# A change to a kernel

A Trainium2 kernel in raw Bass. Each change is traced through the code before it is run; then its result is given, and at the end why.

## The inputs

From the reference program:

~~~python
D_MODEL = 1024
BATCH = 1
SEQ = 256
DEPTH = 2
N_META = 16
BLOCK = 128
PAD = BLOCK - N_META
MLA_HEADS = 8
MLA_NOPE = 64
MLA_ROPE = 32
MLA_QK = MLA_NOPE + MLA_ROPE
MLA_V = 64
Q_LORA = 384
KV_LORA = 256
ROPE_BASE = 10000.0
FOX_HEADS = 8
FOX_DIM = 64
CONV_WIDTH = 3
D_FF = 4 * D_MODEL
EPS = 1e-6
NEG = -1e30
N_EVEN = (DEPTH + 1) // 2
N_ODD = DEPTH // 2
ATTN_SPLITS = (Q_LORA, KV_LORA, MLA_ROPE, FOX_HEADS * FOX_DIM, FOX_HEADS * FOX_DIM, FOX_HEADS * FOX_DIM, FOX_HEADS)
ATTN_IN = Q_LORA + KV_LORA + MLA_ROPE + 3 * FOX_HEADS * FOX_DIM + FOX_HEADS
MIX_OUT = MLA_HEADS * MLA_V + FOX_HEADS * FOX_DIM
N_MIXERS = 2
N_ATTN_LAYERS = (DEPTH + 1) // 2
N_MLSTM_LAYERS = DEPTH // 2
DA_HEADS = 8
DA_HEAD_DIM = 64
DA_V_DIM = 2 * DA_HEAD_DIM
DA_PROJ = 3 * DA_HEADS * 2 * DA_HEAD_DIM
Q_BLOCK = 128
REL_BUCKETS = 32
REL_MAX_DIST = 128
ML_HEADS = 4
ML_V_DIM = D_MODEL // ML_HEADS
ML_QK_DIM = ML_V_DIM // 2
ML_CHUNK = 64
CONV_WIDTH_2 = 4
D_FF_2 = 4 * D_MODEL
def setup_inputs(seed=0):
    out = dict(first_inputs(seed))
    for name, value in second_inputs(seed + 1).items():
        if name != "x":
            out[name + "_2"] = value
    return out
def setup_inputs(seed=0):
    import zlib
    import numpy as np
    out = dict(_drawn_inputs(seed))
    spreads = {}
    factors = {'g_mix': 3.331,
     'g_mlp': 3.057,
     'g_cq': 8.0,
     'g_ckv': 8.0,
     'g_q_mla': 8.0,
     'g_k_mla': 8.0,
     'g_q_fox': 8.0,
     'g_k_fox': 8.0,
     'b_forget': 64.0,
     'attn_lambda_q1_2': 200.0,
     'attn_lambda_k1_2': 3.395,
     'attn_lambda_q2_2': 23.208,
     'mlstm_norm_2': 13.216,
     'mlstm_b_i_2': 200.0,
     'mlstm_conv_b_2': 200.0,
     'mlstm_head_norm_2': 128.321,
     'rel_bias_2': 4.664,
     'attn_norm_2': 8.0,
     'attn_lambda_k2_2': 8.0,
     'attn_subln_2': 8.0,
     'mlp_norm_2': 8.0,
     'mlstm_conv_w_2': 4.613}
    for name, (base, spread) in spreads.items():
        noise = np.random.default_rng([zlib.crc32(name.encode()), seed]).standard_normal(out[name].shape)
        drawn = base * np.exp(spread * noise) if base else spread * noise
        out[name] = __import__('jax').numpy.asarray(drawn.astype(out[name].dtype))
    for name, factor in factors.items():
        out[name] = (out[name] * factor).astype(out[name].dtype)
    return out
~~~

## The kernel

This version passes the check below. Parts that the changes do not touch are left out, as marked.

~~~python
from contextlib import ExitStack
import concourse.bass as bass
from concourse import mybir
F32 = mybir.dt.float32
F32R = mybir.dt.float32r
ALU = mybir.AluOpType
ACT = mybir.ActivationFunctionType
P = 128
D = 1024
KB = D // P
N_META, SEQ = 16, 256
T = N_META + SEQ
HALO = N_META - 2
# ... lines 14 to 21 left out
HEADS = 8
NOPE, ROPE, QK, DV = 64, 32, 96, 64
Q_LORA, KV_LORA = 384, 256
CQB, CKVB = Q_LORA // P, KV_LORA // P
FOX = 64
# ... lines 27 to 29 left out
S = SEQ
TS = S // P
BUCKETS = 32
ML_HEADS = 4
ML_V = D // ML_HEADS
ML_QK = ML_V // 2
COL_GATES = 3 * D
RAW = 4
RING = 4
PSR = 4
MISC = 4
# ... lines 41 to 50 left out
def shape_constants():
# ... lines 52 to 63 left out
    sel = np.zeros((ML_HEADS, ML_HEADS, P), f)
# ... lines 65 to 75 left out
def plan():
    blocks, groups, base = [], 0, {}
    def add(stage, kind, count, per_group):
        nonlocal groups
        base[stage] = (len(blocks), groups)
        for n in range(count):
            blocks.append((kind, groups + n // per_group, n % per_group))
        groups += -(-count // per_group)
# ... lines 84 to 94 left out
    add("c_out", "std", KB, 2)
    add("up1", "std", FB, 2)
    add("dn1", "std", FB, 2)
    add("d_in", "std", 3 * KB, 2)
# ... lines 99 to 107 stand in the diff
    return blocks, base
VEC_A = [("g_mix", 16, P), ("g_mlp", 16, P), ("g_cq", CQB, P), ("g_ckv", CKVB, P), ("conv_w", 24, P),
         ("g_q_mla", 1, QK), ("g_k_mla", 1, QK), ("g_q_fox", 1, FOX), ("g_k_fox", 1, FOX), ("b_forget", 1, HEADS)]
VEC_B = [("attn_norm_2", 8, P), ("attn_subln_2", 1, P), ("mlstm_norm_2", 8, P), ("mlstm_conv_w_2", 32, P),
         ("mlstm_conv_b_2", 8, P), ("mlstm_head_norm_2", 8, P), ("mlp_norm_2", 16, P), ("final_norm_2", 8, P),
         ("mlstm_b_i_2", 1, ML_HEADS), ("mlstm_b_f_2", 1, ML_HEADS)]
def rows_of(vecs):
    at, n = {}, 0
    for name, r, _ in vecs:
        at[name] = n
        n += r
    return at, n
def build(nc, d, out):
    blocks, base = plan()
    n_blocks = len(blocks)
    B = {k: v[0] for k, v in base.items()}
    G = {k: v[1] for k, v in base.items()}
# ... lines 125 to 130 left out
    O, total = {}, 0
    for name, n in counts:
        O[name] = total
# ... lines 134 to 136 left out
    FULL, HALOED, LAST = (0, T), (HALO, T - HALO), (N_META, S)
# ... lines 138 to 143 left out
    with ExitStack() as ctx:
        def sb(name, shape, dt=F32, at=ctx):
            return at.enter_context(nc.sbuf_tensor(name, shape, dt))
        def sem(name):
            return ctx.enter_context(nc.semaphore(name))
        PS = ctx.enter_context(nc.psum_tensor("PS", [P, 8, 512], F32))
# ... lines 150 to 153 left out
        x2, y2 = sb("x2", [P, KB * 2 * T], F32R), sb("y2", [P, KB * 2 * T], F32R)
        xh, xl, yh, yl = (x2, 0), (x2, T), (y2, 0), (y2, T)
        ident, ones = sb("ident", [P, P]), sb("ones", [P, P])
        vrow_a, vrow_b = sb("vrow_a", [na, P]), sb("vrow_b", [nb, P])
        vec_a, vec_b = sb("vec_a", [P, na]), sb("vec_b", [P, nb])
        eps = sb("eps", [P, 2])
        lnv, rstd, rstd2 = sb("lnv", [P, T]), sb("rstd", [P, T]), sb("rstd2", [P, T])
        sq, acc = sb("sq", [P, 2, T]), sb("acc", [P, T])
        act_r, act_s = sb("act_r", [P, 2, T]), sb("act_s", [P, 2, T])
# ... lines 163 to 202 left out
        with ExitStack() as s:
            mz = sb("mz", [P, 3 * KB * S], F32, s)
            mqk, mt1 = sb("mqk", [P, KB * S], F32, s), sb("mt1", [P, KB * S], F32, s)
            mvt = sb("mvt", [P, TS, D], F32, s)
            mgate = sb("mgate", [ML_HEADS, 10, S], F32, s)
            sel = sb("sel", [ML_HEADS, ML_HEADS * P], F32, s)
            m_u = sb("m_u", [P, TS, ML_HEADS], F32, s)
            m_e, m_p = sb("m_e", [P, 2, TS, S], F32, s), sb("m_p", [P, 2, TS, S], F32, s)
            m_h, m_sq = sb("m_h", [P, 2, 2, S], F32, s), sb("m_sq", [P, 2, S], F32, s)
            m_em, m_d, m_rs = sb("m_em", [P, 2, S], F32, s), sb("m_d", [P, 2, S], F32, s), sb("m_rs", [P, 2, S], F32, s)
        raw_ready = [sem(f"raw_ready{i}") for i in range(RAW)]
        names = """w_hi w_lo w_used psum_read const_in vec_in x_in lam_in_s rel_in rel_out mask_in hankel_in sel_in
            relu_done dn_scaled out_h cs_ready const_set pool_set pro_t pro_ev h_ready x_hi x_ready sq_ready acc_ready norm_mm norm_ln norm_read rstd_ready
            y_hi y_ready hid_hi hid_sq hid_ready dve_step out_n out_t out_left out_right out_sent
            c_hi c_lo c_sq c_sum c_row c_ln gq_set fg_abs fg_ln fg_rows fg_sent
# ... lines 218 to 224 stand in the diff
        block = ctx.enter_context(nc.Block())
        def std(ap):
            return ap.rearrange("p (k c) -> p k c", k=KB)
# ... lines 228 to 251 left out
        def at(buf, n, tok):
            if isinstance(buf, tuple):
                return buf[0][:, bass.ds(n * (2 * T) + (buf[1] + tok[0]), tok[1])]
            return buf[:, bass.ds(n * T + tok[0], tok[1])]
        def hid(buf, n, count):
            return buf[0][:, bass.ds(n * (2 * count) + buf[1] * count, count)]
        def both(buf, k, tok):
            return buf[0].rearrange("p (k a t) -> p k a t", k=KB, a=2)[:, k, :, tok[0]:tok[0] + tok[1]]
        def both_hid(n, count):
            return hid2[:, n * 2 * count:(n + 1) * 2 * count].rearrange("p (a t) -> p a t", a=2)
        def zb(buf, n):
            return buf[:, bass.ds(n * S, S)]
# ... lines 264 to 268 left out
        def vb(name, k=0, lo=0, hi=P):
            return vec_b[lo:hi, row_b[name] + k:row_b[name] + k + 1]
        def f32(ap):
            return ap.bitcast(F32)
        def kpn(w):
            return w.rearrange("(k p) n -> p k n", p=P)
        def bank(stage, o):
            return (O[stage] + o + 1) % PSR
        def a_bank(o):
# ... lines 278 to 287 stand in the diff
        T_BANK, A_O_BANK, SIDE = 5, 6, 7
        FOX_J = (0, 1, 2, 3, 7, 8, 9, 10)
        LATENT = {13: 4, 15: 2, 16: 3, 17: 0, 18: 1}
        LATENT_SQ = (act_r[:, 0, :], act_r[:, 1, :], act_s[:, 0, :], act_s[:, 1, :], tmp[:, 0, :])
# ... lines 292 to 294 left out
        MAP_BANK = ((0, 1), (2, 5))
        D_FLIP_AT = (4, 7)
# ... lines 297 to 313 left out
        def _(sp):
            def load(g, src, i=0, width=2 * P, kbs=KB):
                if g >= RAW:
                    sp.wait_ge(w_lo, i + (last_block[g - RAW] + 1))
                dst = raw[g % RAW][:, 0:kbs * width].rearrange("p (k c) -> p k c", k=kbs)
                sp.dma_start(dst, src).then_inc(raw_ready[g % RAW], 16)
            def linear(stage, w, cols):
                for n, c in enumerate(cols):
                    load(G[stage] + n, kpn(w)[:, :, c:c + 2 * P])
            def mlp(m):
                with sp.Fori(0, FB // 8) as i:
                    for jj in range(4):
                        load(G[f"up{m}"] + jj, kpn(UPW[m])[:, :, bass.ds(i * D + jj * 2 * P, 2 * P)], i * 8)
                with sp.Fori(0, 2) as i:
                    for jj in range(8):
# ... lines 329 to 338 stand in the diff
            sp.dma_start(vrow_a[:, :], d["v_rows_a"]).then_inc(Z["vec_in"], 16)
            sp.dma_start(vrow_b[:, :], d["v_rows_b"]).then_inc(Z["vec_in"], 16)
            half = HEADS * FOX // 2
# ... lines 342 to 352 left out
            linear("c_in", d["w_in_conv"][0], [*range(D, 3 * D, 2 * P), *range(0, D, 2 * P)])
            linear("c_out", d["w_out_conv"][0], range(0, D, 2 * P))
            mlp(1)
            thirds("d_in", d["attn_w_in_2"][0])
# ... lines 357 to 365 stand in the diff
                sp.wait_ge(Z["out_left"], a + 1)
                sp.wait_ge(Z["out_right"], a + 1)
                sp.dma_start(out[0, a * P:(a + 1) * P, :], x_tok[:, a, :]).then_inc(Z["out_sent"], 16)
            sp.wait_ge(Z["out_sent"], 16 * TS)
        @block.scalar
        def _(act):
            A = nc.scalar.activation
            def split_hi(b, i=0, per=8):
                if b >= n_blocks:
                    return
                g = blocks[b][1]
                act.wait_ge(raw_ready[g % RAW], i * (16 * (per // 2 // RAW)) + 16 * (g // RAW + 1))
                if b >= RING:
                    act.wait_ge(w_used, i * per + (b - RING + 1))
                A(part_view(whi, b), raw_view(b), ACT.Copy).then_inc(w_hi, 1)
# ... lines 381 to 386 left out
            def norm(n, tok):
                rms(n, rstd, D, tok[1], Z["rstd_ready"], n + 1)
# ... lines 389 to 401 left out
            def out_proj(stage, n, tok):
                for j in range(KB):
                    if j < KB - 1:
                        split_hi(B[stage] + j + RING)
                    residual(n, j, tok, (psum_read, O[stage] + j + 1) if n == 1 else (Z["out_h"], KB * (n // 2 - 1) + j + 1))
                split_hi(B[stage] + KB - 1 + RING)
# ... lines 408 to 598 left out
            for n in range(N_D + 7):
# ... lines 600 to 618 left out
                if hd is not None:
                    act.wait_ge(Z["d_res"], hd + 1)
                    A(at(yh, hd, LAST), d_o[:, hd % 2, :], ACT.Copy).then_inc(Z["y_hi"], 1)
            out_proj("d_out", 5, LAST)
            mlp(2, LAST)
            act.wait_ge(w_used, B["m_in"])
            act.dma_start(sel[:, :], d["c_sel"]).then_inc(Z["sel_in"], 16)
            norm(6, LAST)
            def log_sum(t, x, done, n):
                A(t, x, ACT.Abs).then_inc(done, 1)
                act.wait_ge(done, n + 1)
                A(t, t, ACT.Exp, scale=-1.0).then_inc(done, 1)
                act.wait_ge(done, n + 2)
# ... lines 632 to 695 stand in the diff
            for a in range(TS):
                act.wait_ge(Z["out_t"], 2 * a + 1)
                A(x_tok[:, a, 0:512], PS[:, 2 * a, :], ACT.Copy).then_inc(Z["out_left"], 1)
        @block.vector
        def _(dve):
            V = nc.vector
            steps = [0]
            def step(ins):
                steps[0] += 1
                ins.then_inc(Z["dve_step"], 1)
                dve.wait_ge(Z["dve_step"], steps[0])
            def mul(o, a, b):
                return V.tensor_tensor(o, a, b, ALU.mult)
            def stt(o, a, s, b, op0, op1):
                return V.scalar_tensor_tensor(out=o, in0=a, scalar=s, in1=b, op0=op0, op1=op1)
# ... lines 711 to 717 left out
            def norm(n, tok, squared=False):
                dve.wait_ge(Z["rstd_ready"], n + 1)
                refine(n, rstd, D, tok[1])
                if squared:
                    step(mul(rstd2[:, 0:tok[1]], rstd[:, 0:tok[1]], rstd[:, 0:tok[1]]))
            def split_lo(b, i=0, per=8):
                if b >= n_blocks:
                    return
                dve.wait_ge(w_hi, i * per + (b + 1))
                V.tensor_tensor(part_view(wlo, b), raw_view(b), f32(part_view(whi, b)), ALU.subtract).then_inc(w_lo, 1)
# ... lines 728 to 736 left out
            def out_proj(stage, n, tok):
# ... lines 738 to 993 left out
                    V.tensor_tensor(at(yl, bl, FULL), PS[:, SIDE, 0:T], f32(at(yh, bl, FULL)), ALU.subtract).then_inc(Z["y_ready"], 1)
# ... lines 995 to 1036 left out
                    V.tensor_tensor(at(yl, f, LAST), cs[:, f % 2, :], f32(at(yh, f, LAST)), ALU.subtract).then_inc(Z["y_ready"], 1)
# ... lines 1038 to 1061 left out
            def d_max(n):
# ... lines 1063 to 1067 left out
                for m in range(2):
                    ins = V.tensor_tensor_reduce(out=d_sm[:, n % 2, m, 0:w], in0=PS[:, MAP_BANK[m][n % 2], 0:w],
# ... lines 1070 to 1085 left out
            for n in range(N_D + 8):
                if n < N_D:
                    d_max(n)
                if n >= 7 and (n - 7) % TS == 0 and (n - 7) // TS < HEADS:
                    hd = (n - 7) // TS
                    dve.wait_ge(Z["d_rs"], hd + 1)
                    if hd >= 2:
                        dve.wait_ge(Z["y_ready"], 16 + hd - 1)
# ... lines 1094 to 1097 left out
                if n >= 9 and (n - 9) % TS == 0 and (n - 9) // TS < HEADS:
                    hd = (n - 9) // TS
                    dve.wait_ge(Z["y_hi"], 16 + hd + 1)
                    V.tensor_tensor(at(yl, hd, LAST), d_o[:, hd % 2, :], f32(at(yh, hd, LAST)), ALU.subtract).then_inc(Z["y_ready"], 1)
            out_proj("d_out", 5, LAST)
# ... lines 1103 to 1134 stand in the diff
                    step(V.memset(mgate[:, 8, :], 0.0))
                    step(V.tensor_tensor_scan(mgate[:, 4, :], mgate[:, 3, :], mgate[:, 8, :], 0.0, ALU.add, ALU.add))
                    step(V.tensor_tensor(mgate[:, 5, :], mgate[:, 0, :], mgate[:, 4, :], ALU.subtract))
                    step(V.tensor_tensor_scan(mgate[:, 6, :], mgate[:, 5, :], mgate[:, 5, :], 0.0, ALU.max, ALU.max))
# ... lines 1139 to 1205 stand in the diff
            dve.wait_ge(Z["sq_ready"], 9 * KB)
            for k in range(KB):
                stt(at(h, k, LAST), at(h, k, LAST), gain(8, k), rstd[:, 0:S], ALU.mult, ALU.mult).then_inc(Z["out_n"], 1)
            for a in range(TS):
                dve.wait_ge(Z["out_t"], 2 * a + 2)
                V.tensor_copy(x_tok[:, a, 512:D], PS[:, 2 * a + 1, :]).then_inc(Z["out_right"], 1)
        @block.gpsimd
        def _(pool):
            Gp = nc.gpsimd
            def sums(n, count, loop=False):
                if n >= 1:
                    pool.wait_ge(Z["norm_mm"], n - 1 + 1)
                Gp.memset(acc[:, 0:count], 0.0).then_inc(Z["acc_ready"], 1)
                def add(k, i=0):
                    pool.wait_ge(Z["sq_ready"], i * 4 + (8 * n + k + 1))
                    pool.wait_ge(Z["acc_ready"], i * 4 + (9 * n + k + 1))
                    Gp.tensor_tensor(acc[:, 0:count], acc[:, 0:count], sq[:, k % 2, 0:count], ALU.add).then_inc(Z["acc_ready"], 1)
# ... lines 1223 to 1259 left out
            Gp.memset(a_pT[:, :, :], 0.0).then_inc(Z["pool_set"], 1)
            pool.wait_ge(Z["pool_set"], 8)
            Gp.memset(a_st[:, :, :], 1.0).then_inc(Z["pool_set"], 1)
            pool.wait_ge(Z["pool_set"], 9)
            Gp.memset(rope[0:NOPE, :], 1.0).then_inc(Z["pool_set"], 1)
# ... lines 1265 to 1268 left out
            for f in range(KB):
                pool.wait_ge(Z["cc_acc"], f + 1)
                Gp.tensor_tensor(cy[:, f, :], cy[:, f, :], rstd[:, 2:2 + S], ALU.mult).then_inc(Z["cc_y"], 1)
            for m in (1, 2, 3):
                sums(2 * m + 1, S)
                squares(m, S)
# ... lines 1275 to 1303 stand in the diff
            mm = nc.tensor.matmul
            def product(b, k, cols, xs_hi, xs_lo, dst, first, last):
                whi_b, wlo_b = cols(whi[b % RING], k), cols(wlo[b % RING], k)
# ... lines 1307 to 1309 left out
            def paired(b, k, xs_hi, xs_both, dst, first, last):
                mm(dst.rearrange("p (a t) -> p a t", a=2), std_cols(whi[b % RING], k), xs_both, start=first, stop=False)
                return mm(dst[:, S:2 * S], std_cols(wlo[b % RING], k), xs_hi, start=False, stop=last)
            def std_cols(buf, k):
                return std(buf[:, :])[:, k, :]
            def free_bank(stage, o, i=0):
                if O[stage] + o >= PSR:
                    pe.wait_ge(psum_read, i + (O[stage] + o - PSR + 1))
            def linear(stage, j, xhi, xlo, tok, ready=None, i=0, o=None, pair=False):
# ... lines 1319 to 1332 left out
            def x_blocks(n):
                return Z["x_ready"], [(k, 8 * n + k + 1) for k in range(KB)]
            def norm(n, count, src=None):
                idx = n
                if n == 1:
                    pe.wait_ge(Z["hln"], HEADS + N_MLA)
                pe.wait_ge(Z["acc_ready"], 9 * n + 9)
                if idx >= 1:
                    pe.wait_ge(Z["norm_read"], idx)
                mm(PS[:, MISC, 0:count], ones[:, :], acc[:, 0:count], start=True, stop=True).then_inc(Z["norm_mm"], 1)
            def out_proj(stage, mixer, tok):
# ... lines 1344 to 1625 left out
            for n in range(N_D + 4):
# ... lines 1627 to 1632 left out
                if n >= 5 and (n - 5) % TS == 0:
# ... lines 1634 to 1636 left out
                        pe.wait_ge(Z["d_ln"], hd)
                    else:
                        pe.wait_ge(Z["norm_read"], 4 + 1)
# ... lines 1640 to 1714 stand in the diff
            for a in range(TS):
                for f in range(KB):
                    pe.wait_ge(Z["out_n"], f + 1)
# ... lines 1718 to 1754 left out
~~~

## The check

Each version is built for the chip and then run in the instruction-level simulator with its race detector on. The run must end, and the outputs must be finite and agree with the reference within bounds. A version can fail by a data race, a semaphore race, a deadlock, NaN or inf, wrong values, a read of memory that it has not written, or a refusal by the build. The simulator fills memory that was never written with NaN and refuses most reads of bytes that still belong to an earlier tile.

## Change 1, to the kernel above

~~~diff
--- before.py
+++ after.py
@@ -99,9 +99,9 @@
     add("d_out", "std", KB, 2)
     add("up2", "std", FB, 2)
     add("dn2", "std", FB, 2)
-    add("m_in", "std", 2 * KB, 2)
+    add("m_in", "std", 4, 2)
     add("m_gate", "gate", 1, 1)
-    add("m_v", "std", KB, 2)
+    add("m_rest", "std", 20, 2)
     add("m_out", "std", KB, 2)
     add("up3", "std", FB, 2)
     add("dn3", "std", FB, 2)
@@ -218,7 +218,7 @@
             hsq_ready hss hln hrs hnorm vt_t vt_ev
             a_s a_max a_exp a_t a_pt a_o a_half a_on a_ot cc_w0 cc_acc cc_y
             d_flip d_vt d_bias d_vtok d_hi d_lo d_s d_max d_exp d_prob d_t d_pt d_o d_osq d_ss d_ln d_rs d_res lam_dot lam_exp lam_done
-            mq_conv mq_conv_odd mq_odd_step mq_log mq_arg mq_exp mq_done ms_log ms_arg m_vt m_vtok mg_abs mg_ln mg_rows mg_t mg_u
+            ms_done mq_conv mq_conv_odd mq_odd_step mq_log mq_arg mq_exp mq_done ms_log ms_arg m_vt m_vtok mg_abs mg_ln mg_rows mg_t mg_u
             m_bc m_arg m_w m_mask m_s m_pr m_nd m_em m_abs m_dmax m_rden m_hn m_hsq m_ss m_ln m_rs m_out""".split()
         Z = {n: sem(n) for n in names}
         w_hi, w_lo, w_used, psum_read = Z["w_hi"], Z["w_lo"], Z["w_used"], Z["psum_read"]
@@ -278,10 +278,16 @@
             return (o + 1) % PSR if o < A_LEAD or o >= O["a_om"] else (o + 1) % 2
         N_A = 2 * HEADS * NT
         N_D = HEADS * TS
-        M_GATE = 2 * KB
         M_BLOCKS = 3 * KB + 1
-        CONV_AT = {1 + 5 * f // 2: f for f in range(KB)}
-        LOG_AT = KB + 3
+        M_TAIL = 4
+        M_GATE = 4
+        M_Z = (0, 1, 4, 5, None, 16, 17, 8, 9, 2, 3, 18, 19, 10, 11, 6, 7, 20, 21, 12, 13, 22, 23, 14, 15)
+        QK_AT = (0, 2, 3, 1, 9, 10, 15, 16)
+        QK_POOL = (3, 5, 7)
+        QK_LOG = (2, 4, 5, 6, 10, 13, 16, 19)
+        O_AT = (7, 8, 13, 14, 19, 20, 23, 24)
+        V_AT = (7, 13, 19, 23)
+        S_AT = (7, 13, 19, 22)
         og = mz[:, KB * S:2 * KB * S]
         N_PRO = 3
         A_LEAD = 13
@@ -329,10 +335,10 @@
                         ng, kc = jj // 4, jj % 4
                         w = kpn(DNW[m][kc * D:(kc + 1) * D, :])
                         load(G[f"dn{m}"] + jj, w[:, :, bass.ds(i * (4 * P) + ng * 2 * P, 2 * P)], i * 16)
-            def thirds(stage, w, step=1):
-                with sp.Fori(0, 3 // step + step // 2) as i:
+            def thirds(stage, w):
+                with sp.Fori(0, 3) as i:
                     for jj in range(4):
-                        load(G[stage] + jj, kpn(w)[:, :, bass.ds(i * step * D + jj * 2 * P, 2 * P)], i * 8)
+                        load(G[stage] + jj, kpn(w)[:, :, bass.ds(i * D + jj * 2 * P, 2 * P)], i * 8)
             wa = d["w_in_attn"][0]
             sp.dma_start(x_tok[:, :, :], d["x"][0].rearrange("(a p) n -> p a n", p=P)).then_inc(Z["x_in"], 16)
             sp.dma_start(meta_tok[:, :], d["meta_tokens"]).then_inc(Z["x_in"], 16)
@@ -357,9 +363,11 @@
             linear("d_out", d["attn_w_out_2"][0], range(0, D, 2 * P))
             mlp(2)
             wm = d["mlstm_w_in_2"][0]
-            thirds("m_in", wm, 2)
-            load(G["m_gate"], kpn(wm)[:, :, COL_GATES:COL_GATES + 2 * ML_HEADS], width=2 * ML_HEADS)
-            linear("m_v", wm, range(D, 2 * D, 2 * P))
+            for n, z in enumerate(M_Z[0:M_GATE:2] + M_Z[M_GATE + 1::2]):
+                if n == 2:
+                    load(G["m_gate"], kpn(wm)[:, :, COL_GATES:COL_GATES + 2 * ML_HEADS], width=2 * ML_HEADS)
+                c = z * P + (0 if z < KB else D if z < 2 * KB else -D)
+                load(G["m_in"] + n if n < 2 else G["m_rest"] + n - 2, kpn(wm)[:, :, c:c + 2 * P])
             linear("m_out", d["mlstm_w_out_2"][0], range(0, D, 2 * P))
             mlp(3)
             for a in range(TS):
@@ -632,64 +640,75 @@
                 A(t, t, ACT.Ln, bias=1.0).then_inc(done, 1)
             def gate_exp(f):
                 act.wait_ge(Z["ms_arg"], f + 1)
-                A(zb(og, f), zb(og, f), ACT.Exp)
-            for j in range(M_BLOCKS):
-                split_hi(B["m_in"] + j + RING)
-                if j - 3 in CONV_AT:
-                    f = CONV_AT[j - 3]
-                    act.wait_ge(Z["mq_arg"], f + 1)
-                    A(zb(mt1, f), zb(mt1, f), ACT.Exp).then_inc(Z["mq_exp"], 1)
-                if j - 1 in CONV_AT:
-                    f = CONV_AT[j - 1]
-                    act.wait_ge(Z[("mq_conv", "mq_conv_odd")[f % 2]], f // 2 + 1)
-                    log_sum(act_s[:, f % 2, 0:S], zb(mqk, f), Z["mq_log"], 3 * f)
-                if 0 <= j - LOG_AT - 2 < KB:
-                    gate_exp(j - LOG_AT - 2)
-                if 0 <= j - LOG_AT < KB:
-                    f = j - LOG_AT
-                    act.wait_ge(psum_read, O["m_in"] + KB + f + 1)
-                    log_sum(act_r[:, f % 2, 0:S], zb(og, f), Z["ms_log"], 3 * f)
-                if j == M_GATE + 1:
-                    act.wait_ge(Z["mg_abs"], 1)
-                    A(mgate[:, 2, :], mgate[:, 2, :], ACT.Exp, scale=-1.0).then_inc(Z["mg_ln"], 1)
-                    act.wait_ge(Z["mg_ln"], 1)
-                    A(mgate[:, 2, :], mgate[:, 2, :], ACT.Ln, bias=1.0).then_inc(Z["mg_ln"], 1)
-            for half in range(2):
-                act.wait_ge(Z["m_vt"], half + 1)
-                A(mvt[:, :, half * 512:(half + 1) * 512], PS[:, 6 - 2 * half:8 - 2 * half, :], ACT.Copy).then_inc(Z["m_vtok"], 1)
-            def m_weights(hd):
-                for j in range(TS):
-                    act.wait_ge(Z["m_arg"], TS * hd + j + 1)
-                    A(m_e[:, hd % 2, j, j * P:S], m_e[:, hd % 2, j, j * P:S], ACT.Exp).then_inc(Z["m_w"], 1)
-            for n in range(-1, ML_HEADS + 3):
-                if n + 1 < ML_HEADS:
-                    m_weights(n + 1)
-                hd = n - 1
-                if 0 <= hd < ML_HEADS:
+                A(zb(og, f), zb(og, f), ACT.Exp).then_inc(Z["ms_done"], 1)
+            for j in range(M_BLOCKS + M_TAIL):
+                if j - 1 in V_AT:
+                    hd = V_AT.index(j - 1)
+                    act.wait_ge(Z["m_vt"], hd + 1)
+                    A(mvt[:, :, hd * ML_V:(hd + 1) * ML_V], PS[:, 7, :].rearrange("p (a c) -> p a c", a=TS), ACT.Copy)\
+                        .then_inc(Z["m_vtok"], 1)
+                if j - 1 in S_AT:
+                    hd = S_AT.index(j - 1)
+                    act.wait_ge(Z["m_bc"], hd + 1)
+                    A(m_em[:, hd % 2, :], PS[:, 5, S:2 * S], ACT.Copy, scale=-1.0).then_inc(Z["m_em"], 1)
+                    for t in range(TS):
+                        act.wait_ge(Z["m_arg"], TS * hd + t + 1)
+                        A(m_e[:, hd % 2, t, t * P:S], m_e[:, hd % 2, t, t * P:S], ACT.Exp).then_inc(Z["m_w"], 1)
+                if j - 3 in S_AT:
+                    hd = S_AT.index(j - 3)
                     r = hd % 2
                     act.wait_ge(Z["m_nd"], 2 * hd + 1)
-                    A(m_d[:, r, :], PS[:, 4 + r, 0:S], ACT.Abs).then_inc(Z["m_abs"], 1)
+                    A(m_d[:, r, :], PS[:, MISC, 0:S], ACT.Abs).then_inc(Z["m_abs"], 1)
                     act.wait_ge(Z["m_abs"], 2 * hd + 1)
                     A(m_d[:, r, :], m_d[:, r, :], ACT.Ln, bias=eps[:, 1:2]).then_inc(Z["m_abs"], 1)
-                if 0 <= n < ML_HEADS:
-                    act.wait_ge(Z["m_bc"], n + 1)
-                    A(m_em[:, n % 2, :], PS[:, n % 2, S:2 * S], ACT.Copy, scale=-1.0).then_inc(Z["m_em"], 1)
-                if 0 <= hd < ML_HEADS:
                     act.wait_ge(Z["m_dmax"], hd + 1)
                     A(m_d[:, r, :], m_d[:, r, :], ACT.Exp, scale=-1.0).then_inc(Z["m_rden"], 1)
                     act.wait_ge(Z["m_hn"], hd + 1)
                     if hd >= 1:
                         act.wait_ge(Z["m_ss"], hd)
                     A(m_sq[:, :, :], m_h[:, r, :, :], ACT.Square).then_inc(Z["m_hsq"], 1)
+                if j - 5 in S_AT:
+                    hd = S_AT.index(j - 5)
+                    r = hd % 2
                     act.wait_ge(Z["m_ss"], hd + 1)
-                    A(m_rs[:, r, :], PS[:, 4 + r, S:2 * S], ACT.Ln, bias=eps[:, 0:1], scale=1.0 / ML_V).then_inc(Z["m_ln"], 1)
+                    A(m_rs[:, r, :], PS[:, MISC, S:2 * S], ACT.Ln, bias=eps[:, 0:1], scale=1.0 / ML_V).then_inc(Z["m_ln"], 1)
                     act.wait_ge(Z["m_ln"], hd + 1)
                     A(m_rs[:, r, :], m_rs[:, r, :], ACT.Exp, scale=-0.5).then_inc(Z["m_rs"], 1)
-                hd = n - 2
-                if 0 <= hd < ML_HEADS:
+                if j - 6 in S_AT:
+                    hd = S_AT.index(j - 6)
                     act.wait_ge(Z["m_out"], hd + 1)
                     yv = y2.rearrange("p (k a t) -> p k a t", k=KB, a=2)[:, 2 * hd:2 * hd + 2, 0, N_META:T]
                     A(yv, m_h[:, hd % 2, :, :], ACT.Copy).then_inc(Z["y_hi"], 1)
+                if j == M_GATE + 1:
+                    act.wait_ge(Z["mg_abs"], 1)
+                    A(mgate[:, 2, :], mgate[:, 2, :], ACT.Exp, scale=-1.0).then_inc(Z["mg_ln"], 1)
+                    act.wait_ge(Z["mg_ln"], 1)
+                    A(mgate[:, 2, :], mgate[:, 2, :], ACT.Ln, bias=1.0).then_inc(Z["mg_ln"], 1)
+                if j in QK_LOG:
+                    c = QK_LOG.index(j)
+                    f = M_Z[QK_AT[c]]
+                    if c in QK_POOL:
+                        act.wait_ge(Z["mq_conv_odd"], QK_POOL.index(c) + 1)
+                    else:
+                        act.wait_ge(Z["mq_conv"], c + 1 - (c > 3) - (c > 5))
+                    if c >= 2:
+                        act.wait_ge(Z["mq_arg"], c - 1)
+                    log_sum(act_s[:, c % 2, 0:S], zb(mqk, f), Z["mq_log"], 3 * c)
+                if j - 2 in QK_LOG:
+                    c = QK_LOG.index(j - 2)
+                    f = M_Z[QK_AT[c]]
+                    act.wait_ge(Z["mq_arg"], c + 1)
+                    A(zb(mt1, f), zb(mt1, f), ACT.Exp).then_inc(Z["mq_exp"], 1)
+                if j - 2 in O_AT:
+                    gate_exp(O_AT.index(j - 2))
+                if j < M_BLOCKS:
+                    split_hi(B["m_in"] + j + RING)
+                if j in O_AT:
+                    f = O_AT.index(j)
+                    act.wait_ge(psum_read, O["m_in"] + j + 1)
+                    if f >= 2:
+                        act.wait_ge(Z["ms_arg"], f - 1)
+                    log_sum(act_r[:, f % 2, 0:S], zb(og, f), Z["ms_log"], 3 * f)
             out_proj("m_out", 7, LAST)
             mlp(3, LAST)
             norm(8, LAST)
@@ -1103,32 +1122,66 @@
             mlp(2, LAST)
             norm(6, LAST)
             dve.wait_ge(w_used, B["m_in"])
-            for j in range(M_BLOCKS):
-                dve.wait_ge(w_used, B["m_in"] + j + 1)
-                if j == M_GATE:
-                    gp = PS[:, bank("m_in", j), 0:S]
-                    mul(mgate[:, 0, :], gp[0:ML_HEADS, :], rstd[0:ML_HEADS, 0:S])
-                    mul(mgate[:, 1, :], gp[32:32 + ML_HEADS, :], rstd[32:32 + ML_HEADS, 0:S]).then_inc(psum_read, 1)
-                else:
-                    mul(zb(mz, j - (j > M_GATE)), PS[:, bank("m_in", j), 0:S], rstd[:, 0:S]).then_inc(psum_read, 1)
-                split_lo(B["m_in"] + j + RING)
-                if j in CONV_AT and CONV_AT[j] % 2 == 0:
-                    f = CONV_AT[j]
-                    acc_f, z_f = mqk[:, f * S:(f + 1) * S], mz[:, f * S:(f + 1) * S]
-                    dve.wait_ge(psum_read, O["m_in"] + f + 1)
-                    step(V.tensor_scalar(acc_f, z_f, vb("mlstm_conv_w_2", 3 * KB + f), vb("mlstm_conv_b_2", f), ALU.mult, ALU.add))
-                    for back in (1, 2, 3):
-                        ins = stt(acc_f[:, back:], z_f[:, 0:S - back], vb("mlstm_conv_w_2", (3 - back) * KB + f), acc_f[:, back:],
-                                  ALU.mult, ALU.add)
-                        if back < 3:
-                            step(ins)
-                        else:
-                            ins.then_inc(Z["mq_conv"], 1)
-                if j == M_GATE:
-                    dve.wait_ge(psum_read, O["m_in"] + j + 1)
-                    V.tensor_scalar(mgate[:, 0, :], mgate[:, 0, :], vb("mlstm_b_i_2", 0, 0, ML_HEADS), None, ALU.add)
-                    step(V.tensor_scalar(mgate[:, 1, :], mgate[:, 1, :], vb("mlstm_b_f_2", 0, 0, ML_HEADS), None, ALU.add))
-                    stt(mgate[:, 2, :], mgate[:, 1, :], -1.0, mgate[:, 1, :], ALU.mult, ALU.max).then_inc(Z["mg_abs"], 1)
+            def m_args(hd):
+                dve.wait_ge(Z["m_bc"], hd + 1)
+                for j in range(TS):
+                    V.tensor_scalar(m_e[:, hd % 2, j, j * P:S], PS[:, 5, j * P:S], m_u[:, j, hd:hd + 1], 0.0, ALU.add, ALU.min)\
+                        .then_inc(Z["m_arg"], 1)
+            def m_products(hd):
+                r = hd % 2
+                if hd >= 2:
+                    dve.wait_ge(Z["m_nd"], 2 * hd - 2)
+                for j in range(TS):
+                    dve.wait_ge(Z["m_s"], TS * (hd + 1))
+                    dve.wait_ge(Z["m_mask"], TS * hd + j + 1)
+                    stt(m_p[:, r, j, j * P:S], PS[:, 6, j * S + j * P:(j + 1) * S], float(ML_QK) ** -0.5, m_e[:, r, j, j * P:S],
+                        ALU.mult, ALU.mult).then_inc(Z["m_pr"], 1)
+            for j in range(M_BLOCKS + M_TAIL):
+                if j == M_GATE + 4:
+                    dve.wait_ge(Z["mg_t"], 1)
+                    V.tensor_copy(m_u[:, :, :].rearrange("p a c -> p (a c)"), PS[:, MISC, 0:TS * ML_HEADS]).then_inc(Z["mg_u"], 1)
+                    dve.wait_ge(Z["mg_u"], 1)
+                if j - 1 in S_AT:
+                    m_args(S_AT.index(j - 1))
+                if j - 2 in S_AT:
+                    m_products(S_AT.index(j - 2))
+                if j - 3 in S_AT:
+                    hd = S_AT.index(j - 3)
+                    r = hd % 2
+                    dve.wait_ge(Z["m_abs"], 2 * hd + 2)
+                    dve.wait_ge(Z["m_em"], hd + 1)
+                    V.tensor_tensor(m_d[:, r, :], m_d[:, r, :], m_em[:, r, :], ALU.max).then_inc(Z["m_dmax"], 1)
+                    dve.wait_ge(Z["m_rden"], hd + 1)
+                    dve.wait_ge(Z["m_nd"], 2 * hd + 2)
+                    if hd >= 2:
+                        dve.wait_ge(Z["y_ready"], 24 + hd - 1)
+                    mul(m_h[:, r, :, :], PS[:, 7, :].rearrange("p (a t) -> p a t", a=2),
+                        m_d[:, r, :].unsqueeze(1).broadcast_to((P, 2, S))).then_inc(Z["m_hn"], 1)
+                if j - 5 in S_AT:
+                    hd = S_AT.index(j - 5)
+                    r = hd % 2
+                    dve.wait_ge(Z["m_rs"], hd + 1)
+                    dve.wait_ge(Z["m_hsq"], hd + 1)
+                    for a in range(2):
+                        ins = stt(m_h[:, r, a, :], m_h[:, r, a, :], vb("mlstm_head_norm_2", 2 * hd + a), m_rs[:, r, :], ALU.mult, ALU.mult)
+                    step(ins)
+                    dve.wait_ge(Z["ms_done"], 2 * hd + 2)
+                    gate = og[:, 2 * hd * S:(2 * hd + 2) * S].rearrange("p (a t) -> p a t", a=2)
+                    mul(m_h[:, r, :, :], m_h[:, r, :, :], gate).then_inc(Z["m_out"], 1)
+                if j - 6 in S_AT:
+                    hd = S_AT.index(j - 6)
+                    dve.wait_ge(Z["y_hi"], 24 + hd + 1)
+                    yv = [y2.rearrange("p (k a t) -> p k a t", k=KB, a=2)[:, 2 * hd:2 * hd + 2, a, N_META:T] for a in (1, 0)]
+                    V.tensor_tensor(yv[0], m_h[:, hd % 2, :, :], f32(yv[1]), ALU.subtract).then_inc(Z["y_ready"], 1)
+                if j - 1 in QK_LOG:
+                    c = QK_LOG.index(j - 1)
+                    f = M_Z[QK_AT[c]]
+                    dve.wait_ge(Z["mq_log"], 3 * c + 3)
+                    stt(zb(mt1, f), zb(mqk, f), 0.0, act_s[:, c % 2, 0:S], ALU.min, ALU.subtract).then_inc(Z["mq_arg"], 1)
+                if j - 1 in O_AT:
+                    f = O_AT.index(j - 1)
+                    dve.wait_ge(Z["ms_log"], 3 * f + 3)
+                    stt(zb(og, f), zb(og, f), 0.0, act_r[:, f % 2, 0:S], ALU.min, ALU.subtract).then_inc(Z["ms_arg"], 1)
                 if j == M_GATE + 2:
                     dve.wait_ge(Z["mg_ln"], 2)
                     step(stt(mgate[:, 3, :], mgate[:, 1, :], 0.0, mgate[:, 2, :], ALU.min, ALU.subtract))
@@ -1139,67 +1192,33 @@
                     step(V.tensor_tensor(mgate[:, 7, :], mgate[:, 4, :], mgate[:, 6, :], ALU.add))
                     V.tensor_scalar(mgate[:, 7, :], mgate[:, 7, :], -EXP_MAX, None, ALU.max)
                     V.tensor_scalar(mgate[:, 9, :], mgate[:, 6, :], -1.0, None, ALU.mult).then_inc(Z["mg_rows"], 1)
-                if j - 2 in CONV_AT:
-                    f = CONV_AT[j - 2]
-                    dve.wait_ge(Z["mq_log"], 3 * f + 3)
-                    stt(zb(mt1, f), zb(mqk, f), 0.0, act_s[:, f % 2, 0:S], ALU.min, ALU.subtract).then_inc(Z["mq_arg"], 1)
-                if 0 <= j - LOG_AT - 1 < KB:
-                    f = j - LOG_AT - 1
-                    dve.wait_ge(Z["ms_log"], 3 * f + 3)
-                    stt(zb(og, f), zb(og, f), 0.0, act_r[:, f % 2, 0:S], ALU.min, ALU.subtract).then_inc(Z["ms_arg"], 1)
-                if j == M_GATE + 7:
-                    dve.wait_ge(Z["mg_t"], 1)
-                    V.tensor_copy(m_u[:, :, :].rearrange("p a c -> p (a c)"), PS[:, 5, 0:TS * ML_HEADS]).then_inc(Z["mg_u"], 1)
-            dve.wait_ge(Z["mg_u"], 1)
-            def m_args(hd):
-                r = hd % 2
-                dve.wait_ge(Z["m_bc"], hd + 1)
-                for j in range(TS):
-                    V.tensor_scalar(m_e[:, r, j, j * P:S], PS[:, r, j * P:S], m_u[:, j, hd:hd + 1], 0.0, ALU.add, ALU.min)\
-                        .then_inc(Z["m_arg"], 1)
-            def m_products(hd):
-                r = hd % 2
-                if hd >= 2:
-                    dve.wait_ge(Z["m_nd"], 2 * hd - 2)
-                for j in range(TS):
-                    dve.wait_ge(Z["m_s"], TS * (hd + 1))
-                    dve.wait_ge(Z["m_mask"], TS * hd + j + 1)
-                    stt(m_p[:, r, j, j * P:S], PS[:, 2 + r, j * S + j * P:(j + 1) * S], float(ML_QK) ** -0.5, m_e[:, r, j, j * P:S],
-                        ALU.mult, ALU.mult).then_inc(Z["m_pr"], 1)
-            for n in range(-1, ML_HEADS + 3):
-                if n + 1 < ML_HEADS:
-                    m_args(n + 1)
-                if 0 <= n < ML_HEADS:
-                    m_products(n)
-                hd = n - 1
-                if 0 <= hd < ML_HEADS:
-                    r = hd % 2
-                    dve.wait_ge(Z["m_abs"], 2 * hd + 2)
-                    dve.wait_ge(Z["m_em"], hd + 1)
-                    V.tensor_tensor(m_d[:, r, :], m_d[:, r, :], m_em[:, r, :], ALU.max).then_inc(Z["m_dmax"], 1)
-                if 0 <= n - 3 < ML_HEADS:
-                    lo = n - 3
-                    dve.wait_ge(Z["y_hi"], 24 + lo + 1)
-                    yv = [y2.rearrange("p (k a t) -> p k a t", k=KB, a=2)[:, 2 * lo:2 * lo + 2, a, N_META:T] for a in (1, 0)]
-                    V.tensor_tensor(yv[0], m_h[:, lo % 2, :, :], f32(yv[1]), ALU.subtract).then_inc(Z["y_ready"], 1)
-                if 0 <= hd < ML_HEADS:
-                    dve.wait_ge(Z["m_rden"], hd + 1)
-                    dve.wait_ge(Z["m_nd"], 2 * hd + 2)
-                    if hd >= 2:
-                        dve.wait_ge(Z["y_ready"], 24 + hd - 1)
-                    mul(m_h[:, r, :, :], PS[:, 6 + r, :].rearrange("p (a t) -> p a t", a=2),
-                        m_d[:, r, :].unsqueeze(1).broadcast_to((P, 2, S))).then_inc(Z["m_hn"], 1)
-                hd = n - 2
-                if 0 <= hd < ML_HEADS:
-                    r = hd % 2
-                    dve.wait_ge(Z["m_rs"], hd + 1)
-                    dve.wait_ge(Z["m_hsq"], hd + 1)
-                    for a in range(2):
-                        ins = stt(m_h[:, r, a, :], m_h[:, r, a, :], vb("mlstm_head_norm_2", 2 * hd + a), m_rs[:, r, :], ALU.mult, ALU.mult)
-                    step(ins)
-                    gate = og[:, 2 * hd * S:(2 * hd + 2) * S].rearrange("p (a t) -> p a t", a=2)
-                    mul(m_h[:, r, :, :], m_h[:, r, :, :], gate).then_inc(Z["m_out"], 1)
-                    dve.wait_ge(Z["m_out"], hd + 1)
+                if j >= M_BLOCKS:
+                    continue
+                dve.wait_ge(w_used, B["m_in"] + j + 1)
+                if j == M_GATE:
+                    gp = PS[:, bank("m_in", j), 0:S]
+                    mul(mgate[:, 0, :], gp[0:ML_HEADS, :], rstd[0:ML_HEADS, 0:S])
+                    mul(mgate[:, 1, :], gp[32:32 + ML_HEADS, :], rstd[32:32 + ML_HEADS, 0:S]).then_inc(psum_read, 1)
+                else:
+                    mul(zb(mz, M_Z[j]), PS[:, bank("m_in", j), 0:S], rstd[:, 0:S]).then_inc(psum_read, 1)
+                split_lo(B["m_in"] + j + RING)
+                if j == M_GATE:
+                    dve.wait_ge(psum_read, O["m_in"] + j + 1)
+                    V.tensor_scalar(mgate[:, 0, :], mgate[:, 0, :], vb("mlstm_b_i_2", 0, 0, ML_HEADS), None, ALU.add)
+                    step(V.tensor_scalar(mgate[:, 1, :], mgate[:, 1, :], vb("mlstm_b_f_2", 0, 0, ML_HEADS), None, ALU.add))
+                    stt(mgate[:, 2, :], mgate[:, 1, :], -1.0, mgate[:, 1, :], ALU.mult, ALU.max).then_inc(Z["mg_abs"], 1)
+                if j in QK_AT and QK_AT.index(j) not in QK_POOL:
+                    f = M_Z[j]
+                    acc_f, z_f = zb(mqk, f), zb(mz, f)
+                    dve.wait_ge(psum_read, O["m_in"] + j + 1)
+                    step(V.tensor_scalar(acc_f, z_f, vb("mlstm_conv_w_2", 3 * KB + f), vb("mlstm_conv_b_2", f), ALU.mult, ALU.add))
+                    for back in (1, 2, 3):
+                        ins = stt(acc_f[:, back:], z_f[:, 0:S - back], vb("mlstm_conv_w_2", (3 - back) * KB + f), acc_f[:, back:],
+                                  ALU.mult, ALU.add)
+                        if back < 3:
+                            step(ins)
+                        else:
+                            ins.then_inc(Z["mq_conv"], 1)
             out_proj("m_out", 7, LAST)
             mlp(3, LAST)
             norm(8, LAST)
@@ -1275,29 +1294,33 @@
                 if m < 3:
                     sums(2 * m + 2, S, True)
                 if m == 2:
-                    for f in range(KB + 1):
-                        if f % 2:
-                            acc_f, z_f = mqk[:, f * S:(f + 1) * S], mz[:, f * S:(f + 1) * S]
-                            pool.wait_ge(psum_read, O["m_in"] + f + 1)
+                    for c in range(KB):
+                        if c in (0, 4, 6):
+                            u = (0, 4, 6).index(c)
+                            j = QK_AT[QK_POOL[u]]
+                            f = M_Z[j]
+                            acc_f, z_f = zb(mqk, f), zb(mz, f)
+                            pool.wait_ge(psum_read, O["m_in"] + j + 1)
                             Gp.tensor_scalar(acc_f, z_f, vb("mlstm_conv_w_2", 3 * KB + f), vb("mlstm_conv_b_2", f),
                                              ALU.mult, ALU.add).then_inc(Z["mq_odd_step"], 1)
                             for back in (1, 2, 3):
                                 term = mt1[:, f * S:(f + 1) * S - back]
-                                pool.wait_ge(Z["mq_odd_step"], 6 * (f // 2) + 2 * back - 1)
+                                pool.wait_ge(Z["mq_odd_step"], 6 * u + 2 * back - 1)
                                 Gp.tensor_scalar(term, z_f[:, 0:S - back], vb("mlstm_conv_w_2", (3 - back) * KB + f), None, ALU.mult)\
                                     .then_inc(Z["mq_odd_step"], 1)
-                                pool.wait_ge(Z["mq_odd_step"], 6 * (f // 2) + 2 * back)
+                                pool.wait_ge(Z["mq_odd_step"], 6 * u + 2 * back)
                                 Gp.tensor_tensor(acc_f[:, back:], acc_f[:, back:], term, ALU.add)\
                                     .then_inc(Z["mq_odd_step" if back < 3 else "mq_conv_odd"], 1)
-                        if f >= 1:
-                            pool.wait_ge(Z["mq_exp"], f)
-                            Gp.tensor_tensor(zb(mqk, f - 1), zb(mqk, f - 1), zb(mt1, f - 1), ALU.mult).then_inc(Z["mq_done"], 1)
-                    for hd in range(ML_HEADS):
-                        for j in range(TS):
-                            pool.wait_ge(Z["m_w"], TS * hd + j + 1)
-                            tri = m_e[:, hd % 2, j, j * P:(j + 1) * P]
-                            Gp.affine_select(out=tri, in_=tri, compare_op=ALU.is_ge, fill=0.0, base=0, pattern=[[1, P]],
-                                             channel_multiplier=-1).then_inc(Z["m_mask"], 1)
+                        f = M_Z[QK_AT[c]]
+                        pool.wait_ge(Z["mq_exp"], c + 1)
+                        Gp.tensor_tensor(zb(mqk, f), zb(mqk, f), zb(mt1, f), ALU.mult).then_inc(Z["mq_done"], 1)
+                        if c in (2, 4, 6, 7):
+                            hd = (2, 4, 6, 7).index(c)
+                            for t in range(TS):
+                                pool.wait_ge(Z["m_w"], TS * hd + t + 1)
+                                tri = m_e[:, hd % 2, t, t * P:(t + 1) * P]
+                                Gp.affine_select(out=tri, in_=tri, compare_op=ALU.is_ge, fill=0.0, base=0, pattern=[[1, P]],
+                                                 channel_multiplier=-1).then_inc(Z["m_mask"], 1)
             sums(8, S)
         @block.tensor
         def _(pe):
@@ -1640,75 +1663,91 @@
                     mm(PS[:, MISC, 0:S], ones[:, :], d_sq[:, hd % 2, :], start=True, stop=True).then_inc(Z["d_ss"], 1)
             out_proj("d_out", 2, LAST)
             mlp(2, LAST)
-            for j in range(2 * KB):
-                linear("m_in", j, xh, xl, LAST, x_blocks(6) if j == 0 else None)
-                if j == 1:
-                    norm(6, S)
-            def m_value_tiles(half, bank0):
+            def m_value_tiles(hd):
+                last_v = (6, 12, 18, 22)[hd]
+                pe.wait_ge(psum_read, O["m_in"] + last_v + 1)
+                if hd:
+                    pe.wait_ge(Z["m_hn"], hd)
                 for a in range(TS):
-                    for f in range(KB // 2):
-                        c = (2 * KB + half * (KB // 2) + f) * S + a * P
-                        last = nc.tensor.transpose(PS[:, bank0 + a, f * P:(f + 1) * P], mz[:, c:c + P], ident[:, :])
+                    for f in range(2):
+                        c = (2 * KB + 2 * hd + f) * S + a * P
+                        last = nc.tensor.transpose(PS[:, 7, a * ML_V + f * P:a * ML_V + (f + 1) * P], mz[:, c:c + P], ident[:, :])
                 last.then_inc(Z["m_vt"], 1)
-            for j in range(M_GATE, M_BLOCKS):
-                linear("m_in", j, xh, xl, LAST)
-                if j == M_GATE + 6:
-                    pe.wait_ge(Z["mg_rows"], 1)
-                    for a in range(TS):
-                        last = nc.tensor.transpose(PS[:, 5, a * ML_HEADS:(a + 1) * ML_HEADS], mgate[:, 5, a * P:(a + 1) * P],
-                                                   ident[0:ML_HEADS, 0:ML_HEADS])
-                    last.then_inc(Z["mg_t"], 1)
-                if j == M_GATE + 7:
-                    pe.wait_ge(psum_read, O["m_in"] + M_GATE + 5)
-                    m_value_tiles(0, 6)
-            pe.wait_ge(psum_read, O["m_out"])
-            pe.wait_ge(Z["norm_read"], 6 + 1)
-            pe.wait_ge(Z["mg_u"], 1)
-            m_value_tiles(1, 4)
-            pe.wait_ge(Z["sel_in"], 16)
             def m_scores(hd):
-                r = hd % 2
-                if hd >= 2:
-                    pe.wait_ge(Z["m_arg"], TS * (hd - 1))
-                    pe.wait_ge(Z["m_em"], hd - 1)
+                if hd == 0:
+                    pe.wait_ge(Z["sel_in"], 16)
+                else:
+                    pe.wait_ge(Z["m_arg"], TS * hd)
+                    pe.wait_ge(Z["m_em"], hd)
                 for half, row in ((0, 9), (1, 7)):
-                    last = mm(PS[:, r, half * S:(half + 1) * S], sel[:, hd * P:(hd + 1) * P], mgate[:, row, :], start=True, stop=True)
+                    last = mm(PS[:, 5, half * S:(half + 1) * S], sel[:, hd * P:(hd + 1) * P], mgate[:, row, :], start=True, stop=True)
                 last.then_inc(Z["m_bc"], 1)
-                pe.wait_ge(Z["mq_done"], KB)
-                if hd >= 2:
-                    pe.wait_ge(Z["m_pr"], TS * (hd - 1))
+                pe.wait_ge(Z["mq_done"], (2, 4, 7, 8)[hd])
+                if hd:
+                    pe.wait_ge(Z["m_pr"], TS * hd)
                 for j in range(TS):
-                    mm(PS[:, 2 + r, j * S + j * P:(j + 1) * S], mqk[:, (4 + hd) * S + j * P:(4 + hd) * S + (j + 1) * P],
+                    mm(PS[:, 6, j * S + j * P:(j + 1) * S], mqk[:, (4 + hd) * S + j * P:(4 + hd) * S + (j + 1) * P],
                        mqk[:, hd * S + j * P:(hd + 1) * S], start=True, stop=True).then_inc(Z["m_s"], 1)
             def m_sums(hd):
                 r = hd % 2
-                if hd >= 2:
-                    pe.wait_ge(Z["m_ln"], hd - 1)
-                    pe.wait_ge(Z["m_hn"], hd - 1)
-                pe.wait_ge(Z["m_vtok"], 2)
+                if hd:
+                    pe.wait_ge(Z["m_ln"], hd)
+                    pe.wait_ge(Z["m_hn"], hd)
+                else:
+                    pe.wait_ge(Z["mg_u"], 1)
                 pe.wait_ge(Z["m_pr"], TS * (hd + 1))
                 for j in range(TS):
-                    last = mm(PS[:, 4 + r, j * P:S], ones[:, :], m_p[:, r, j, j * P:S], start=(j == 0), stop=(j == TS - 1))
+                    last = mm(PS[:, MISC, j * P:S], ones[:, :], m_p[:, r, j, j * P:S], start=(j == 0), stop=(j == TS - 1))
                 last.then_inc(Z["m_nd"], 1)
+                pe.wait_ge(Z["m_vtok"], hd + 1)
                 for a in range(2):
                     for j in range(TS):
                         c = (2 * hd + a) * P
-                        last = mm(PS[:, 6 + r, a * S + j * P:(a + 1) * S], mvt[:, j, c:c + P], m_p[:, r, j, j * P:S],
+                        last = mm(PS[:, 7, a * S + j * P:(a + 1) * S], mvt[:, j, c:c + P], m_p[:, r, j, j * P:S],
                                   start=(j == 0), stop=(j == TS - 1))
                 last.then_inc(Z["m_nd"], 1)
-            for n in range(-1, ML_HEADS + 1):
-                if n + 1 < ML_HEADS:
-                    m_scores(n + 1)
-                if 0 <= n < ML_HEADS:
-                    m_sums(n)
-                hd = n - 1
-                if 0 <= hd < ML_HEADS:
-                    pe.wait_ge(Z["m_hsq"], hd + 1)
-                    pe.wait_ge(Z["m_abs"], 2 * hd + 1)
-                    for a in range(2):
-                        last = mm(PS[:, 4 + hd % 2, S:2 * S], ones[:, :], m_sq[:, a, :], start=(a == 0), stop=(a == 1))
-                    last.then_inc(Z["m_ss"], 1)
-            out_proj("m_out", 3, LAST)
+            def m_squares(hd):
+                pe.wait_ge(Z["m_hsq"], hd + 1)
+                pe.wait_ge(Z["m_abs"], 2 * hd + 1)
+                for a in range(2):
+                    last = mm(PS[:, MISC, S:2 * S], ones[:, :], m_sq[:, a, :], start=(a == 0), stop=(a == 1))
+                last.then_inc(Z["m_ss"], 1)
+            def m_out(j, ks):
+                b = B["m_out"] + j
+                if ks[0] == 0:
+                    free_bank("m_out", j)
+                    pe.wait_ge(w_lo, b + 1)
+                for k in ks:
+                    pe.wait_ge(Z["y_ready"], 24 + k // 2 + 1)
+                    last = paired(b, k, at(yh, k, LAST), both(yh, k, LAST), PS[:, bank("m_out", j), :], k == 0, k == KB - 1)
+                if ks[-1] == KB - 1:
+                    last.then_inc(w_used, 1)
+            for j in range(M_BLOCKS + M_TAIL):
+                if j < M_BLOCKS:
+                    linear("m_in", j, xh, xl, LAST, x_blocks(6) if j == 0 else None)
+                else:
+                    m_out(j - M_BLOCKS, range(6))
+                if j == 1:
+                    norm(6, S)
+                if j == M_GATE + 3:
+                    pe.wait_ge(Z["mg_rows"], 1)
+                    pe.wait_ge(Z["norm_read"], 7)
+                    for a in range(TS):
+                        last = nc.tensor.transpose(PS[:, MISC, a * ML_HEADS:(a + 1) * ML_HEADS], mgate[:, 5, a * P:(a + 1) * P],
+                                                   ident[0:ML_HEADS, 0:ML_HEADS])
+                    last.then_inc(Z["mg_t"], 1)
+                if j - 4 in S_AT:
+                    m_squares(S_AT.index(j - 4))
+                if j - 2 in S_AT:
+                    m_sums(S_AT.index(j - 2))
+                if j in V_AT:
+                    m_value_tiles(V_AT.index(j))
+                if j in S_AT:
+                    m_scores(S_AT.index(j))
+            for j in range(4):
+                m_out(j, range(6, KB))
+            for j in range(4, KB):
+                m_out(j, range(KB))
             mlp(3, LAST)
             norm(8, S)
             pe.wait_ge(psum_read, total)
~~~

### Trace

1. Hunks in order.
- plan(): m_in 4, gate 1, m_rest 20 blocks.
- names: adds ms_done.
- Constants: M_GATE=4, M_TAIL=4, M_Z, QK_AT, QK_POOL, QK_LOG, O_AT, V_AT, S_AT.
- sp: thirds loses step; m_in loads follow M_Z.
- ACT, DVE: the m_in loop and the head loop merge into one of 29 trips.
- pool: conv, exp product and masks in order c.
- PE: banks MISC, 5, 6, 7 replace the pairs 0-7; m_out starts inside the loop.

2. Blocks. M_Z has 25 entries with None at 4, so M_BLOCKS=25 fits. `M_Z[0:4:2]` gives 0, 4; `M_Z[5::2]` gives 16, 8, 2, 18, 10, 6, 20, 12, 22, 14. Each z+1 sits in the next slot, so a 2P-wide load serves both. Columns: z<8 at zP, 8..15 at 2D and up, 16..23 at D and up, the same meaning mz had before. There are 2+1+10=13 groups, as 8+1+4 was. The raw slots keep their rotation.

3. Convolutions. QK_AT maps c=0..7 to f=0,4,5,1,2,3,6,7. The pool takes c=3,5,7 (j=1,10,16); DVE takes c=0,1,2,4,6, so mq_conv reaches 1,2,3,4,5. ACT waits `c + 1 - (c > 3) - (c > 5)`: 1,2,3,4,5. The pool's mq_odd_step grows 1+3+2=6 per unit, matching `6 * u`. The scores wait for mq_done 2,4,7,8: head 1 needs f=1,5 (c=3,2), head 2 needs f=2,6 (c=4,6), head 3 needs f=3,7 (c=5,7). All are covered.

4. Are the log scratch halves reused too early? act_s at c waits `mq_arg` >= c-1, meaning c-2 was read. act_r at f waits ms_arg >= f-1. Both close. O_AT slots hold z=8..15 in order. gate_exp(7) is at trip 26, and DVE's last gate product at trip 27 waits ms_done 8.

5. Deadlock, first head. PE 7 issues mg_t, the value tiles (psum_read of block 6), then the m_bc matmuls, then waits mq_done 2. That comes from pool c=1 after ACT's exp at trip 6, whose mq_arg is DVE trip 5 and mq_log ACT trip 4. No cycle. DVE 8 copies m_u first, then m_args(0). ACT 8 waits m_vt 1, m_bc 1, m_arg 2. The pool masks head 0 after c=2 (exp at ACT 7). DVE 9 forms the products and PE 9 sums. At trip 10 ACT and DVE exchange m_abs, m_dmax, m_rden, m_hn in matching order. PE 11 squares, trip 12 m_rs and m_out, trip 13 the y split.

6. Middle head, hd=2. PE 19 value tiles wait m_hn 2 (DVE 16); scores wait mq_done 7, pool c=6, exp at ACT 18. Pool c=6 multiplies before its mask waits for m_w 6 (ACT 20, m_bc 3 already sent). The conv for c=7 is issued at the head of pool c=6, and ACT asks for it at 19. No cycle.

7. Last head. PE 22 scores need mq_done 8: ACT exp at 21, pool past mask 2. PE 23 does squares(2), then value_tiles(3) with m_hn 3 from DVE 22. PE 24 sums(3) needs m_pr 8 (DVE 24), m_ln 3 and m_vtok 4 (ACT 24). ACT and DVE 25 need m_nd 7 and 8. PE 25 m_out(0, range(6)) needs y_ready 27, given by DVE 25, which waits only on PE 24 and on ACT 25. PE 26 squares(3), 27 m_out, 28 the last split. 29 trips reach S_AT[3]+6=28.

8. Buffers. m_h[r] for hd=2 waits y_ready 25. m_p[r] waits m_nd 2hd-2. m_sq waits m_ss hd. m_e[r] of hd-2 was masked and read by DVE before m_args(hd), which waits for m_bc hd+1, sent by PE after it had waited for m_pr of hd-2. m_d and m_em of hd-2 were read before m_hn and m_dmax, which ACT waited for. The removed `dve.wait_ge(Z["m_out"], ...)` is covered: DVE's y subtraction waits y_hi, which ACT sends only after m_out.

9. PSUM writes. Bank 5: scores wait m_arg 2hd and m_em hd. Bank 6: wait m_pr 2hd, and DVE waits for both m_s. Bank 7: tiles wait m_hn hd; the numerator matmuls wait m_vtok hd+1. MISC: mg_t waits norm_read 7; sums(0) waits mg_u, later ones m_ln hd; squares wait m_abs 2hd+1 before writing the other half. Every PE write is ordered against readers of the whole bank.

10. m_out opens four groups at once. Would first_mm of one clear another? Their banks, (O+26+j)%4, are four distinct banks, and start is true only at k=0 over all 512 columns. The second pass runs k=6,7 with start False after y_ready 28. Weight slots b%RING stay held, since w_used rises only at k=7. The ACT splits that refill them are in out_proj, after the loop. w_lo for B["m_out"]+3 comes at DVE trip 24. free_bank looks at blocks read by trip 24. The old out_proj body on PE is left out; the printed `paired` operands match its helpers.

11. Bank 5 reads. After m_bc, ACT runs `A(m_em..., PS[:, 5, S:2 * S], ...)` before its m_arg wait, while DVE's m_args reads PS[:, 5, j*P:S]. Does anything order the two? No line does; in the old loop m_em came after m_weights had waited for m_arg. The Trainium skill's PSUM page counts two engines reading one bank and quadrant at once as a collision. Both are reads of disjoint columns, so the data has no conflict; only a detector that counts reads against reads at bank level would refuse it. This stays open.

12. Operands: the PSUM reads on DVE use one PSUM tensor each, the pool touches only SBUF, and vb scalars are [P,1]. ms_done has one writer, and its waits are by count. mgate rows 7 and 9 are published by mg_rows at DVE trip 6, before PE 7.

13. Weighing: indices, counts, slots and trip order all close. The riskiest new access is bank 7, shared by tiles and numerators, closed by `pe.wait_ge(Z["m_vtok"], hd + 1)` and `pe.wait_ge(Z["m_hn"], hd)`. The remaining risk is the unordered read pair on bank 5, which would show as a bank conflict. The forecast is a pass.

Verdict before the run: it passes the check (chance of passing: 70 in 100).

### Result

The version failed with a data race.

~~~text
PsumBankConflict: PSUM bank conflict (core 0): DVE READ(PS) and the earlier Activation READ(PS) both use PSUM bank 5, partitions 0-31, and nothing orders them: the earlier instruction is Activation instruction #927 and engine DVE is only synchronized with Activation instructions through #922.
Prior Instruction I-3110 : ACT Activation wait:S[m_bc]>=1 out=[dt.float32@m_em_set:[[512, 128], [1, 256]]] in=[dt.float32@PS_set+2816:[[4096, 128], [1, 256]], 0, -1, 0] func=ActivationFunctionType.Copy  update:S[m_em]++1
Current Instruction I-6753 : DVE TensorScalarPtr wait:S[m_bc]>=1 out=[dt.float32@m_e_set:[[1024, 128], [1, 256]]] in=[dt.float32@PS_set+2560:[[4096, 128], [1, 256]], dt.float32@m_u_set:[[8, 128], [1, 1]], 0] op0=AluOpType.add reverse0=False op1=AluOpType.min reverse1=False apply_transpose=False is_tensor_scalar_addr=False is_scalar_tensor_tensor=False is_tensor_tensor_scan=False negate_second_output=False  update:S[m_arg]++1
~~~

## Trying a fix

Step 11 found this: the Activation copy, #927, reads bank 5 at PS+2816 into m_em while the DVE reads PS+2560 into m_e, both released by m_bc>=1. The copy must follow both m_arg increments; moving it below the exponential loop reuses those waits.

~~~diff
--- before.py
+++ after.py
@@ -650,9 +650,9 @@
                 if j - 1 in S_AT:
                     hd = S_AT.index(j - 1)
-                    act.wait_ge(Z["m_bc"], hd + 1)
-                    A(m_em[:, hd % 2, :], PS[:, 5, S:2 * S], ACT.Copy, scale=-1.0).then_inc(Z["m_em"], 1)
                     for t in range(TS):
                         act.wait_ge(Z["m_arg"], TS * hd + t + 1)
                         A(m_e[:, hd % 2, t, t * P:S], m_e[:, hd % 2, t, t * P:S], ACT.Exp).then_inc(Z["m_w"], 1)
+                    act.wait_ge(Z["m_bc"], hd + 1)
+                    A(m_em[:, hd % 2, :], PS[:, 5, S:2 * S], ACT.Copy, scale=-1.0).then_inc(Z["m_em"], 1)
                 if j - 3 in S_AT:
                     hd = S_AT.index(j - 3)
~~~

The copy now follows m_arg 2*hd+2, so both DVE reads of bank 5 are finished. The next head's DVE reads wait for m_bc, which the PE sends only after waiting for m_em. No new cycle appears, since m_args needs no m_em, and counts are unchanged. The other shared banks, MISC and 7, look ordered by m_nd, m_abs, m_vtok and m_hn. What remains is a second fault hidden in the long merged loop or in left-out lines. Chance of passing: 84 in 100.

The patched version passed the check.

The run confirms that moving the copy clears the reported conflict and that nothing behind it fails; the patched version was not run on a chip. It cures the fault: ACT now copies after the head's two exponentials and their `m_arg` waits, which is also the order that the old loop had. "The copy must follow both m_arg increments" is too strict: DVE could instead wait for `m_em` of the same head before `m_args`.

## Why change 1 failed

The rule is that ScalarE and VectorE may not read one PSUM bank and quadrant without an order between them, even at disjoint columns. The Trainium skill's PSUM page reports that such an overlap raises PSUM_COLLISION (status 1004) and mostly returns wrong data. Before the change, ACT had passed both `m_arg` waits of a head in `m_weights` before its copy. The change put the copy ahead of those waits, so `m_bc` alone released both the copy and the DVE reads of bank 5. On a chip. The failing version: not run.

The trace in hindsight. Step 11 went wrong at its close. It found the exact pair, noted the order that the old loop gave, and then left the matter open with "only a detector that counts reads against reads at bank level would refuse it". Its ground, "so the data has no conflict", is false for a chip: the PSUM page, which the step itself cites, includes reads against reads, whichever columns are touched, and reports wrong data from them. Step 13 then forecast a pass over a pair already shown to be unordered.

Step 9's closing sentence, "Every PE write is ordered against readers of the whole bank", covers PE against readers only; it does not compare the readers of bank 5 with each other.

Step 2's "the same meaning mz had before" holds: 8..15 load from 2D and 16..23 from D.

To carry over. When a change reorders PSUM accesses on ScalarE and VectorE, list every pair of accesses by the two engines to the same bank and quadrant and require an order between them, by one wait or a chain of waits, even for two reads of disjoint columns.
